# Layout of the resident hi/lo activation buffers: a wider pitch between the eight feature chunks, with the buffers around them shifted accordingly

A Trainium2 kernel in raw Bass, reviewed for correctness before it was run.

## The reference

~~~python
import math
import jax, jax.numpy as jnp
from jax import lax
import numpy as np
D_MODEL = 1024
BATCH = 1
SEQ = 512
DEPTH = 2
MEM_LEN = 256
Q_BLOCK = 128
NSA_Q_BLOCK = 32
N_BUCKETS = 32
MAX_DISTANCE = 128
RMS_EPS = 1e-6
ROPE_THETA = 10000.0
NEG_INF = -1e30
D_FF = 2816
A_HEADS = 8
A_KV = 2
A_GRP = A_HEADS // A_KV
A_DH = 64
CMP_LEN = 32
CMP_STRIDE = 16
SLC_LEN = 64
SLC_TOP = 16
WIN = 512
FORCE_BONUS = 1e3
B_HEADS = 8
B_DH = 64
IDX_HEADS = 8
IDX_DH = 32
IDX_TOPK_MAX = 256
C_HEADS = 8
C_Q_RANK = 256
C_KV_RANK = 128
C_DN = 64
C_DR = 32
C_DV = 64
D_HEADS = 4
D_DH = 64
D_DV = 128
X_HEADS = 4
X_DH = 128
N_BIAS_HEADS = A_HEADS + B_HEADS + D_HEADS
EV_SIZES = (A_HEADS * A_DH, 6 * A_KV * A_DH, 3 * A_HEADS,
            B_HEADS * B_DH, B_DH, B_DH, IDX_HEADS * IDX_DH, IDX_DH, IDX_HEADS)
EV_IN = sum(EV_SIZES)
EV_OUT = A_HEADS * A_DH + B_HEADS * B_DH
OD_SIZES = (C_Q_RANK, C_KV_RANK, C_DR, D_HEADS * 2 * D_DH, D_HEADS * 2 * D_DH, D_HEADS * D_DV)
OD_IN = sum(OD_SIZES)
OD_OUT = C_HEADS * C_DV + D_HEADS * D_DV
kernel_name = 'hybrid_nsa_dsa_mla_diff_macaron_block'
def rmsnorm(x, g):
    x32 = x.astype(jnp.float32)
    y = x32 * lax.rsqrt(jnp.mean(x32 * x32, axis=-1, keepdims=True) + RMS_EPS)
    return (y * g.astype(jnp.float32)).astype(x.dtype)
def swiglu(h, wg, wu, wd):
    return (jax.nn.silu(h @ wg) * (h @ wu)) @ wd
def split_cols(p, sizes):
    return jnp.split(p, [int(c) for c in np.cumsum(sizes)[:-1]], axis=-1)
def masked_softmax(logits, mask):
    p = jax.nn.softmax(jnp.where(mask, logits, NEG_INF), axis=-1)
    return p * mask
def rel_bucket(dist):
    max_exact = N_BUCKETS // 2
    d = jnp.maximum(dist, 0)
    log_ratio = jnp.log(jnp.maximum(d, 1).astype(jnp.float32) / max_exact) / math.log(MAX_DISTANCE / max_exact)
    large = jnp.minimum(max_exact + (log_ratio * (N_BUCKETS - max_exact)).astype(jnp.int32), N_BUCKETS - 1)
    return jnp.where(d < max_exact, d, large)
def rel_bias(dist, tab):
    b = tab.astype(jnp.float32)[rel_bucket(dist)]
    nh = tab.ndim - 1
    return jnp.moveaxis(b, tuple(range(dist.ndim, dist.ndim + nh)), tuple(range(nh)))
def rope(x):
    S = x.shape[1]
    half = x.shape[-1] // 2
    inv = ROPE_THETA ** (-jnp.arange(half, dtype=jnp.float32) / half)
    ang = jnp.arange(S, dtype=jnp.float32)[:, None] * inv[None, :]
    shape = (S,) + (1,) * (x.ndim - 3) + (half,)
    cos, sin = jnp.cos(ang).reshape(shape), jnp.sin(ang).reshape(shape)
    x1 = x[..., :half].astype(jnp.float32)
    x2 = x[..., half:].astype(jnp.float32)
    return jnp.concatenate([x1 * cos - x2 * sin, x1 * sin + x2 * cos], axis=-1).astype(x.dtype)
def blockwise(fn, blk, *q_side):
    B, S = q_side[0].shape[:2]
    n = S // blk
    xs = tuple(jnp.moveaxis(a.reshape((B, n, blk) + a.shape[2:]), 1, 0) for a in q_side)
    out = lax.map(lambda a: fn(a[0], *a[1:]), (jnp.arange(n, dtype=jnp.int32),) + xs)
    return jnp.moveaxis(out, 0, 1).reshape((B, S) + out.shape[3:])
def gather_rows(a, idx):
    return jax.vmap(lambda ai, ii: ai[ii])(a, idx)
def nsa_mixer(q, kv6, gate_logits, tab, cmp_pe, cmp_w):
    B, S = q.shape[:2]
    q = q.reshape(B, S, A_KV, A_GRP, A_DH)
    gate_logits = gate_logits.reshape(B, S, A_KV, A_GRP, 3)
    kv6 = kv6.reshape(B, S, 6, A_KV, A_DH)
    k_c, v_c, k_s, v_s, k_w, v_w = (kv6[:, :, i] for i in range(6))
    tab_g = tab.reshape(N_BUCKETS, A_KV, A_GRP)
    scale = A_DH ** -0.5
    n_cmp = (S - CMP_LEN) // CMP_STRIDE + 1
    cmp_start = jnp.arange(n_cmp) * CMP_STRIDE
    cmp_end = cmp_start + CMP_LEN - 1
    tok = cmp_start[:, None] + jnp.arange(CMP_LEN)[None, :]
    k_cmp = jnp.einsum('bnlgd,lde->bnge', k_c[:, tok] + cmp_pe[0][:, None, :], cmp_w[0])
    v_cmp = jnp.einsum('bnlgd,lde->bnge', v_c[:, tok] + cmp_pe[1][:, None, :], cmp_w[1])
    n_sb = S // SLC_LEN
    n_top = min(SLC_TOP, n_sb)
    sb_start = jnp.arange(n_sb) * SLC_LEN
    overlap = ((cmp_start[:, None] < sb_start[None, :] + SLC_LEN)
               & (cmp_end[:, None] >= sb_start[None, :])).astype(jnp.float32)
    k_sb = k_s.reshape(B, n_sb, SLC_LEN, A_KV, A_DH).transpose(0, 3, 1, 2, 4)
    v_sb = v_s.reshape(B, n_sb, SLC_LEN, A_KV, A_DH).transpose(0, 3, 1, 2, 4)
    k_wp = jnp.pad(k_w, ((0, 0), (WIN, 0), (0, 0), (0, 0)))
    v_wp = jnp.pad(v_w, ((0, 0), (WIN, 0), (0, 0), (0, 0)))
    blk_ids = jnp.arange(n_sb)
    g_ids = jnp.arange(A_KV)[:, None, None]
    def block(qi, qb, gb):
        T = qb.shape[1]
        t = qi * T + jnp.arange(T)
        s_c = (jnp.einsum('btgrd,bngd->bgrtn', qb, k_cmp).astype(jnp.float32) * scale
               + rel_bias(t[:, None] - cmp_end[None, :], tab_g))
        p_c = masked_softmax(s_c, cmp_end[None, :] <= t[:, None])
        o_c = jnp.einsum('bgrtn,bngd->btgrd', p_c.astype(v_cmp.dtype), v_cmp)
        imp = jnp.einsum('bgrtn,nj->bgtj', p_c, overlap)
        cur = (t // SLC_LEN)[:, None]
        forced = (blk_ids == 0) | (blk_ids == cur) | (blk_ids == cur - 1)
        score = jnp.where(blk_ids <= cur, imp + FORCE_BONUS * forced, NEG_INF)
        _, sel = lax.top_k(score, n_top)
        k_sel = jax.vmap(gather_rows)(k_sb, sel).reshape(B, A_KV, T, n_top * SLC_LEN, A_DH)
        v_sel = jax.vmap(gather_rows)(v_sb, sel).reshape(B, A_KV, T, n_top * SLC_LEN, A_DH)
        pos = (sel[..., None] * SLC_LEN + jnp.arange(SLC_LEN)).reshape(B, A_KV, T, n_top * SLC_LEN)
        dist = t[:, None] - pos
        bias_s = jnp.moveaxis(tab_g.astype(jnp.float32)[rel_bucket(dist), g_ids], -1, 2)
        s_s = jnp.einsum('btgrd,bgtkd->bgrtk', qb, k_sel).astype(jnp.float32) * scale + bias_s
        p_s = masked_softmax(s_s, (dist >= 0)[:, :, None])
        o_s = jnp.einsum('bgrtk,bgtkd->btgrd', p_s.astype(v_sel.dtype), v_sel)
        k_win = lax.dynamic_slice_in_dim(k_wp, qi * T, T + WIN, axis=1)
        v_win = lax.dynamic_slice_in_dim(v_wp, qi * T, T + WIN, axis=1)
        s_pos = qi * T - WIN + jnp.arange(T + WIN)
        dist_w = t[:, None] - s_pos[None, :]
        vis_w = (dist_w >= 0) & (dist_w < WIN) & (s_pos[None, :] >= 0)
        s_w = (jnp.einsum('btgrd,bsgd->bgrts', qb, k_win).astype(jnp.float32) * scale
               + rel_bias(dist_w, tab_g))
        p_w = masked_softmax(s_w, vis_w)
        o_w = jnp.einsum('bgrts,bsgd->btgrd', p_w.astype(v_win.dtype), v_win)
        g = jax.nn.sigmoid(gb.astype(jnp.float32))
        o = g[..., 0:1] * o_c + g[..., 1:2] * o_s + g[..., 2:3] * o_w
        return o.astype(qb.dtype)
    out = blockwise(block, NSA_Q_BLOCK, q, gate_logits)
    return out.reshape(B, S, A_HEADS * A_DH)
def dsa_mixer(q, k, v, iq, ik, iw, tab):
    B, S = q.shape[:2]
    k_top = min(IDX_TOPK_MAX, S // 4)
    q = q.reshape(B, S, B_HEADS, B_DH)
    iq = iq.reshape(B, S, IDX_HEADS, IDX_DH)
    scale = B_DH ** -0.5
    key_pos = jnp.arange(S)
    def block(qi, qb, iqb, iwb):
        T = qb.shape[1]
        t = qi * T + jnp.arange(T)
        idx_logit = jax.nn.relu(jnp.einsum('bthd,bsd->bths', iqb, ik).astype(jnp.float32))
        idx_score = jnp.einsum('bth,bths->bts', iwb.astype(jnp.float32), idx_logit)
        idx_score = jnp.where(key_pos[None, :] <= t[:, None], idx_score, NEG_INF)
        _, sel = lax.top_k(idx_score, k_top)
        k_sel = gather_rows(k, sel)
        v_sel = gather_rows(v, sel)
        dist = t[:, None] - sel
        s = (jnp.einsum('bthd,btkd->bhtk', qb, k_sel).astype(jnp.float32) * scale
             + jnp.moveaxis(tab.astype(jnp.float32)[rel_bucket(dist)], -1, 1))
        p = masked_softmax(s, (dist >= 0)[:, None])
        o = jnp.einsum('bhtk,btkd->bthd', p.astype(v_sel.dtype), v_sel)
        return o.reshape(B, T, B_HEADS * B_DH)
    return blockwise(block, Q_BLOCK, q, iq, iw)
def mla_mixer(c_q, c_kv, k_rope, q_norm, kv_norm, w_uq, w_ukv):
    B, S = c_q.shape[:2]
    q = (rmsnorm(c_q, q_norm) @ w_uq).reshape(B, S, C_HEADS, C_DN + C_DR)
    q_nope, q_rope = q[..., :C_DN], rope(q[..., C_DN:])
    kv = (rmsnorm(c_kv, kv_norm) @ w_ukv).reshape(B, S, C_HEADS, C_DN + C_DV)
    k_nope, v = kv[..., :C_DN], kv[..., C_DN:]
    k_r = rope(k_rope)
    scale = (C_DN + C_DR) ** -0.5
    key_pos = jnp.arange(S)
    def block(qi, qn, qr):
        T = qn.shape[1]
        t = qi * T + jnp.arange(T)
        s = (jnp.einsum('bthd,bshd->bhts', qn, k_nope)
             + jnp.einsum('bthd,bsd->bhts', qr, k_r)).astype(jnp.float32) * scale
        p = masked_softmax(s, key_pos[None, :] <= t[:, None])
        o = jnp.einsum('bhts,bshd->bthd', p.astype(v.dtype), v)
        return o.reshape(B, T, C_HEADS * C_DV)
    return blockwise(block, Q_BLOCK, q_nope, q_rope)
def diff_mixer(q, k, v, lam, subln, tab, lam_init):
    B, S = q.shape[:2]
    q = q.reshape(B, S, D_HEADS, 2, D_DH)
    k = k.reshape(B, S, D_HEADS, 2, D_DH)
    v = v.reshape(B, S, D_HEADS, D_DV)
    lam32 = lam.astype(jnp.float32)
    lam_full = jnp.exp(jnp.sum(lam32[0] * lam32[1])) - jnp.exp(jnp.sum(lam32[2] * lam32[3])) + lam_init
    scale = D_DH ** -0.5
    key_pos = jnp.arange(S)
    def block(qi, qb):
        T = qb.shape[1]
        t = qi * T + jnp.arange(T)
        dist = t[:, None] - key_pos[None, :]
        s = jnp.einsum('bthed,bshed->behts', qb, k).astype(jnp.float32) * scale + rel_bias(dist, tab)
        p = masked_softmax(s, dist >= 0)
        a = p[:, 0] - lam_full * p[:, 1]
        o = jnp.einsum('bhts,bshd->bthd', a.astype(v.dtype), v)
        o = rmsnorm(o, subln) * (1.0 - lam_init)
        return o.reshape(B, T, D_HEADS * D_DV)
    return blockwise(block, Q_BLOCK, q)
def mem_xattn(h, m, wq, wkv, wo):
    B, S = h.shape[:2]
    q = (h @ wq).reshape(B, S, X_HEADS, X_DH)
    kv = (m @ wkv).reshape(B, m.shape[1], 2, X_HEADS, X_DH)
    k, v = kv[:, :, 0], kv[:, :, 1]
    s = jnp.einsum('bshd,bmhd->bhsm', q, k).astype(jnp.float32) * X_DH ** -0.5
    p = jax.nn.softmax(s, axis=-1)
    o = jnp.einsum('bhsm,bmhd->bshd', p.astype(v.dtype), v)
    return o.reshape(B, S, X_HEADS * X_DH) @ wo
def even_mixer(h, w_in, w_out, cmp_pe, cmp_w, rel_tab):
    qa, kva, ga, qb, kb, vb, iq, ik, iw = split_cols(h @ w_in, EV_SIZES)
    o_a = nsa_mixer(qa, kva, ga, rel_tab[:, :A_HEADS], cmp_pe, cmp_w)
    o_b = dsa_mixer(qb, kb, vb, iq, ik, iw, rel_tab[:, A_HEADS:A_HEADS + B_HEADS])
    return jnp.concatenate([o_a, o_b], axis=-1) @ w_out
def odd_mixer(h, w_in, w_out, q_norm, kv_norm, w_uq, w_ukv, lam, subln, rel_tab, lam_init):
    c_q, c_kv, k_rope, qd, kd, vd = split_cols(h @ w_in, OD_SIZES)
    o_c = mla_mixer(c_q, c_kv, k_rope, q_norm, kv_norm, w_uq, w_ukv)
    o_d = diff_mixer(qd, kd, vd, lam, subln, rel_tab[:, A_HEADS + B_HEADS:], lam_init)
    return jnp.concatenate([o_c, o_d], axis=-1) @ w_out
def setup_inputs(seed: int = 0) -> dict:
    key = jax.random.key(seed)
    ks = jax.random.split(key, 24)
    n_even = (DEPTH + 1) // 2
    n_odd = DEPTH // 2
    f32 = jnp.float32
    def dense(k, shape, fan_in):
        return jax.random.normal(k, shape, f32) * fan_in ** -0.5
    def gain(k, shape):
        return 1.0 + 0.05 * jax.random.normal(k, shape, f32)
    return {
        'x': jax.random.normal(ks[0], (BATCH, SEQ, D_MODEL), f32),
        'mem': jax.random.normal(ks[1], (BATCH, MEM_LEN, D_MODEL), f32),
        'rel_bias_table': 0.2 * jax.random.normal(ks[2], (N_BUCKETS, N_BIAS_HEADS), f32),
        'norm_pre': gain(ks[3], (DEPTH, 4, D_MODEL)),
        'norm_post': gain(ks[4], (DEPTH, 4, D_MODEL)),
        'mem_norm': gain(ks[5], (DEPTH, D_MODEL)),
        'ffn_wg': dense(ks[6], (DEPTH, 2, D_MODEL, D_FF), D_MODEL),
        'ffn_wu': dense(ks[7], (DEPTH, 2, D_MODEL, D_FF), D_MODEL),
        'ffn_wd': dense(ks[8], (DEPTH, 2, D_FF, D_MODEL), D_FF),
        'ev_w_in': dense(ks[9], (n_even, D_MODEL, EV_IN), D_MODEL),
        'ev_cmp_pe': 0.5 * jax.random.normal(ks[10], (n_even, 2, CMP_LEN, A_DH), f32),
        'ev_cmp_w': dense(ks[11], (n_even, 2, CMP_LEN, A_DH, A_DH), CMP_LEN * A_DH),
        'ev_w_out': dense(ks[12], (n_even, EV_OUT, D_MODEL), EV_OUT),
        'od_w_in': dense(ks[13], (n_odd, D_MODEL, OD_IN), D_MODEL),
        'od_q_norm': gain(ks[14], (n_odd, C_Q_RANK)),
        'od_kv_norm': gain(ks[15], (n_odd, C_KV_RANK)),
        'od_w_uq': dense(ks[16], (n_odd, C_Q_RANK, C_HEADS * (C_DN + C_DR)), C_Q_RANK),
        'od_w_ukv': dense(ks[17], (n_odd, C_KV_RANK, C_HEADS * (C_DN + C_DV)), C_KV_RANK),
        'od_lambda': 0.1 * jax.random.normal(ks[18], (n_odd, 4, D_DH), f32),
        'od_subln': gain(ks[19], (n_odd, D_DV)),
        'od_w_out': dense(ks[20], (n_odd, OD_OUT, D_MODEL), OD_OUT),
        'xa_wq': dense(ks[21], (DEPTH, D_MODEL, X_HEADS * X_DH), D_MODEL),
        'xa_wkv': dense(ks[22], (DEPTH, D_MODEL, 2 * X_HEADS * X_DH), D_MODEL),
        'xa_wo': dense(ks[23], (DEPTH, X_HEADS * X_DH, D_MODEL), X_HEADS * X_DH),
    }
def reference(x, mem, rel_bias_table, norm_pre, norm_post, mem_norm, ffn_wg, ffn_wu, ffn_wd,
              ev_w_in, ev_cmp_pe, ev_cmp_w, ev_w_out, od_w_in, od_q_norm, od_kv_norm, od_w_uq,
              od_w_ukv, od_lambda, od_subln, od_w_out, xa_wq, xa_wkv, xa_wo):
    for i in range(DEPTH):
        g_pre, g_post = norm_pre[i], norm_post[i]
        h = rmsnorm(x, g_pre[0])
        x = x + 0.5 * rmsnorm(swiglu(h, ffn_wg[i, 0], ffn_wu[i, 0], ffn_wd[i, 0]), g_post[0])
        h = rmsnorm(x, g_pre[1])
        if i % 2 == 0:
            e = i // 2
            y = even_mixer(h, ev_w_in[e], ev_w_out[e], ev_cmp_pe[e], ev_cmp_w[e], rel_bias_table)
        else:
            o = i // 2
            lam_init = 0.8 - 0.6 * math.exp(-0.3 * i)
            y = odd_mixer(h, od_w_in[o], od_w_out[o], od_q_norm[o], od_kv_norm[o], od_w_uq[o],
                          od_w_ukv[o], od_lambda[o], od_subln[o], rel_bias_table, lam_init)
        x = x + rmsnorm(y, g_post[1])
        h = rmsnorm(x, g_pre[2])
        m = rmsnorm(mem, mem_norm[i])
        x = x + rmsnorm(mem_xattn(h, m, xa_wq[i], xa_wkv[i], xa_wo[i]), g_post[2])
        h = rmsnorm(x, g_pre[3])
        x = x + 0.5 * rmsnorm(swiglu(h, ffn_wg[i, 1], ffn_wu[i, 1], ffn_wd[i, 1]), g_post[3])
    return x
_drawn_inputs = setup_inputs
def setup_inputs(seed=0):
    import zlib
    import numpy as np
    out = dict(_drawn_inputs(seed))
    spreads = {}
    factors = {'od_q_norm': 8.0, 'od_kv_norm': 3.786, 'od_subln': 14.03}
    for name, (base, spread) in spreads.items():
        noise = np.random.default_rng([zlib.crc32(name.encode()), seed]).standard_normal(out[name].shape)
        drawn = base * np.exp(spread * noise) if base else spread * noise
        out[name] = __import__('jax').numpy.asarray(drawn.astype(out[name].dtype))
    for name, factor in factors.items():
        out[name] = (out[name] * factor).astype(out[name].dtype)
    return out
~~~

## The kernel before

This version passed the check below.

Parts that the change does not touch are left out, as marked.

~~~python
import math
import numpy as np
import concourse.bass as bass
from concourse import mybir
F32, F32R, BF16, I32 = mybir.dt.float32, mybir.dt.float32r, mybir.dt.bfloat16, mybir.dt.int32
ACT, ALU = mybir.ActivationFunctionType, mybir.AluOpType
P = 128
D, T, MEM, DFF, DEPTH = 1024, 512, 256, 2816, 2
KC = D // P
NT = T // P
MT = MEM // P
FC = DFF // P
BUCKETS, MAX_DIST = 32, 128
A_HEADS, B_HEADS, C_HEADS, D_HEADS, X_HEADS = 8, 8, 8, 4, 4
BIAS_HEADS = A_HEADS + B_HEADS + D_HEADS
DH, IDX_HEADS, IDX_DH, TOPK = 64, 8, 32, 128
CMP_LEN, CMP_STRIDE = 32, 16
N_CMP = (T - CMP_LEN) // CMP_STRIDE + 1
GC = 32
DN, DR, DV = 64, 32, 128
EPS = 1e-6
NEG = -1e30
TAKEN = -3e38
LAM_INIT = 0.8 - 0.6 * math.exp(-0.3)
LINE = T + P - 1
LINE_BYTES = 128
RSQRT_SEED = float(0x5F340000)
NEWTON_A, NEWTON_B, HALLEY = 1.5254416, -0.5250442, 0.375
R = 4
HALF = (slice(0, T // 2), slice(T // 2, T))
LAG = (0, 0, 2, 5)
HALVED = {1: (7,), 3: (4, 5, 6, 7), 4: (7,), 5: (7,), 7: (4, 5, 6, 7), 8: (7,)}
POOL_LAST = 5
N_LOGIT, N_PROB, N_PROBT = 3, 5, 3
SCALE_AT, TURN_AT, OUT_AT = 3, 4, 6
DOWN_TILES = (8, 7, 7)
EV_IN, OD_IN = 19, 16
IQ, IK, VG, KB, QB, KCMP, VCMP, KS, VS, KW, VW, QA = 0, 2, 3, 4, 5, 9, 10, 11, 12, 13, 14, 15
CQ, CKV, KR, DQ, DK, DVT = 0, 2, 3, 4, 8, 12
C_ID, C_CAUSAL, C_ROPE, C_END = 0, P, P + T, P + 3 * T
G_PRE, G_POST, G_MEM, G_Q, G_KV, G_SUB = 0, 64, 128, 144, 146, 147
G_END = 148
def plan():
    units, chunks, u, c = {}, {}, 0, 0
    def add(name, nu, nc_):
        nonlocal u, c
        units[name], chunks[name] = u, c
        u, c = u + nu, c + nc_
    def ffn(n):
        add(f"up{n}", 2 * FC, 2 * FC)
        add(f"down{n}", 3 * KC, KC)
    def cross(n):
        add(f"xkv{n}", 2 * X_HEADS, 2 * X_HEADS)
        add(f"xq{n}", X_HEADS, X_HEADS)
        add(f"xo{n}", KC // 2, KC)
    ffn(0)
    add("ev_in", EV_IN, EV_IN)
    add("ev_out", KC, KC)
    cross(0)
    ffn(1)
    ffn(2)
    add("od_in", OD_IN, OD_IN)
    add("uq", 2, C_HEADS)
    add("ukv", 1, 4)
    add("od_out", KC, KC)
    cross(1)
    ffn(3)
    return units, chunks, u
def attention_jobs():
    even = []
    for f in range(A_HEADS // 2):
        for i in range(NT):
            even += [("cmp", f, i), ("slc", f, i), ("win", f, i), ("slc", f + 4, i), ("win", f + 4, i)]
    even += [("dsa", h + e, i) for h in range(0, B_HEADS, 2) for i in range(NT) for e in range(2)]
    diff = [(f"diff{e}", h, i) for h in range(D_HEADS) for i in range(NT) for e in range(2)]
    mla = [("mla", h, i) for h in range(C_HEADS) for i in range(NT)]
    cross = [("x", h, i) for h in range(X_HEADS) for i in range(NT)]
    return [even, cross, diff, mla, cross]
def build(nc, a):
    UNIT, CHUNK, N_UNITS = plan()
    JOBS = attention_jobs()
    JOB0 = [sum(len(j) for j in JOBS[:n]) for n in range(len(JOBS))]
    base = -(-nc.sbuf_base // LINE_BYTES) * LINE_BYTES
    class Region:
        def __init__(self, at):
            self.at = at
        def put(self, name, shape, dt):
            size = int(np.prod(shape[1:])) * (2 if dt == BF16 else 4)
            t = nc.alloc_sbuf_tensor_at(name, shape, dt, offset=self.at)
            self.at += -(-size // LINE_BYTES) * LINE_BYTES
            assert self.at <= nc.sbuf_usable_end, (name, self.at)
            return t
    def view_rows(t):
        return t[:].rearrange("p (i d) -> p i d", i=NT)
    keep = Region(base)
    x = keep.put("x_res", [P, KC, T], F32)
    raw = [keep.put(f"w_raw{j}", [P, KC * P], F32) for j in range(R)]
    w_hi = [keep.put(f"w_hi{j}", [P, KC * P], F32R) for j in range(R)]
    w_lo = [keep.put(f"w_lo{j}", [P, KC * P], F32R) for j in range(R)]
    at_h = keep.at
    h_hi = keep.put("h_hi", [P, KC, T], F32R)
    h_lo = keep.put("h_lo", [P, KC, T], F32R)
    y_ffn = Region(at_h).put("y_ffn", [P, KC, T], F32)
    r_sb = keep.put("r_tok", [P, T], F32)
    sq = [keep.put(f"sq{j}", [P, T], F32) for j in range(2)]
    sq_sum = keep.put("sq_sum", [P, T], F32)
    step = [keep.put(f"step{j}", [P, T], F32) for j in range(2)]
    gains = keep.put("gains", [P, G_END], F32)
    ident = keep.put("ident", [P, P], F32)
    ident_bf = keep.put("ident_bf", [P, P], BF16)
    columns = keep.put("columns", [P, 3], F32)
    ones, zero = columns[:, 0:1], columns[:, 1:2]
    row_ok = columns[:, 2:3]
    rs = keep.put("rsqrt_tmp", [P, 4, 16], F32)
    lam = keep.put("lam", [P, 8], F32)
    neg_max = keep.put("neg_max", [P, 8, 2], F32)
    row_sum = keep.put("row_sum", [P, 8, 2], F32)
    coef = keep.put("coef", [P, 8, 2], F32)
    at_var = keep.at
    m = Region(at_var)
    act_hi = m.put("act_hi", [P, FC, T], F32R)
    act_lo = m.put("act_lo", [P, FC, T], F32R)
    gate = [m.put(f"gate{j}", [P, T], F32) for j in range(2)]
    up = [m.put(f"up{j}", [P, T], F32) for j in range(2)]
    def attention_buffers(m, tag):
        return ([m.put(f"{tag}_logit{j}", [P, T], F32) for j in range(N_LOGIT)],
                [m.put(f"{tag}_prob{j}", [P, T], F32) for j in range(N_PROB)],
                [m.put(f"{tag}_probT{j}", [P, T], F32) for j in range(N_PROBT)])
    m = Region(at_var)
    ev = m.put("ev_proj", [P, EV_IN, T], F32)
    ev_v = m.put("ev_v_rows", [P, 3, NT, P], F32)
    v_pad = [[ev_v[:, 0, :, :], view_rows(step[0])], [ev_v[:, 1, :, :], view_rows(step[1])],
             [ev_v[:, 2, :, :], view_rows(sq[1])]]
    gates = m.put("gates", [P, NT, 3 * A_HEADS], F32)
    kc = m.put("k_cmp", [P, 2 * GC], F32)
    vc = m.put("v_cmp", [P, P], F32)
    cmp_prob = m.put("cmp_prob", [P, 2, NT, 2 * GC], F32)
    at = m.at
    ev_bufs = attention_buffers(m, "ev")
    n = Region(at)
    cmp_w = n.put("cmp_w", [P, 2, CMP_LEN // 2, DH], F32)
    cmp_x = n.put("cmp_x", [P, 2, CMP_LEN // 2, 2, N_CMP], F32)
    vcT = n.put("v_cmpT", [DH, 2, N_CMP], F32)
    ev_causal = n.put("ev_causal", [P, T], F32)
    taken_mask = m.put("sel_mask", [P, NT - 1, T], BF16)
    ev_strip = [m.put(f"ev_strip{j}", [P, T], F32) for j in range(4)]
    cmp_pe = m.put("cmp_pe", [P, 2, CMP_LEN], F32)
    top8 = m.put("top8", [P, NT - 1, 8], F32)
    at = m.at
    n = Region(at + 6144)
    relu = [n.put(f"relu{j}", [P, T], F32) for j in range(2)]
    score = [n.put(f"score{j}", [P, T], F32) for j in range(3)]
    ev_y = Region(at).put("ev_y", [P, KC, T], F32)
    k_st = [[Region(at + 4096 * n + 2048 * p).put(f"k_st{n}_{p}", [P, T], F32R) for p in range(2)] for n in range(4)]
    k_st.append([Region(at_var + 2048 * c).put(f"k_st4_{c}", [P, T], F32R) for c in (KCMP, VCMP)])
    q_st = [Region(at_var + 2048 * j).put(f"q_st{j}", [P, T], F32R) for j in range(4)]
    m = Region(at_var)
    at_od = m.at
    od = m.put("od_proj", [P, OD_IN, T], F32)
    dv = m.put("diff_v", [P, D_HEADS, NT, P], F32)
    od_bufs = attention_buffers(m, "od")
    cq_hi = m.put("cq_hi", [P, 2, T], F32R)
    cq_lo = m.put("cq_lo", [P, 2, T], F32R)
    ckv_hi = m.put("ckv_hi", [P, T], F32R)
    ckv_lo = m.put("ckv_lo", [P, T], F32R)
    at = m.at
    od_strip = [m.put(f"od_strip{j}", [P, T], F32) for j in range(3)]
    n = Region(at)
    od_causal = n.put("od_causal", [P, T], F32)
    rope_t = n.put("rope_table", [P, 2, T], F32)
    rope_x = od_bufs[1][0:4]
    at = m.at
    diff_o = m.put("diff_o", [P, D_HEADS, T], F32)
    diff_sq = m.put("diff_sq", [P, D_HEADS, T], F32)
    od_y = Region(at).put("od_y", [P, KC, T], F32)
    n = Region(at_od)
    mla_v = n.put("mla_v", [P, NT, T], F32)
    mla_q = n.put("mla_q", [P, C_HEADS, T], F32)
    mla_k = n.put("mla_k", [P, C_HEADS, T], F32)
    m = Region(at_var)
    mem_sb = m.put("mem_sb", [P, KC, MEM], F32)
    mem_hi = m.put("mem_hi", [P, KC, MEM], F32R)
    mem_lo = m.put("mem_lo", [P, KC, MEM], F32R)
    r_mem = m.put("r_mem", [P, MEM], F32)
    mem_sq = [m.put(f"mem_sq{j}", [P, MEM], F32) for j in range(2)]
    mem_sum = m.put("mem_sum", [P, MEM], F32)
    xq = m.put("x_q", [P, X_HEADS, T], F32)
    xkv = m.put("x_kv", [P, 2 * X_HEADS, MEM], F32)
    xv = m.put("x_v", [P, X_HEADS, MT, P], F32)
    x_bufs = attention_buffers(m, "x")
    x_y = m.put("x_y", [P, KC, T], F32)
    m = Region(at_var)
    onehot = m.put("onehot", [BUCKETS + 1, LINE + 1], F32)
    table = m.put("table", [BUCKETS + 1, BIAS_HEADS], F32)
    lines = m.put("lines", [BIAS_HEADS, LINE + 1], F32)
    lam_in = m.put("lam_in", [P, 4, DH], F32)
    lam_pr = m.put("lam_pr", [P, 2, DH], F32)
    lines_dram = nc.dram_tensor("bias_lines", [BIAS_HEADS, LINE + 1], F32, kind="Internal").ap()
    line_rows = nc.dram_tensor("bias_line_rows", [BIAS_HEADS, P, LINE + 1], F32, kind="Internal").ap()
    bank = [nc.alloc_psum_tensor(f"bank{b}", [P, 512], F32) for b in range(8)]
    B_STAT, B_RT = 4, 5
    B_T, B_O = (6, 7), (3, 4)
    B_STEP = (6, 7)
    B_SPARE = 7
    scaled_y = [bank[6][:, h] for h in HALF]
    hi_copy = bank[7][:, HALF[0]].bitcast(F32R)
    r_half = (bank[B_RT][:, HALF[0]], bank[B_STAT][:, HALF[1]])
    def bank_of(name, c, half=0):
        kind = name.rstrip("0123")
        if kind in ("up", "ev_in", "od_in") and c == R:
            return B_SPARE
        if kind == "down" and c == KC - 1 and half == 1:
            c -= 1
        return (CHUNK[name] + c) % R
    SQ_SLOTS = [t[:, h] for h in HALF for t in (step[0], step[1], sq[0], sq[1])]
    def sq_slot(i):
        half, c = divmod(i, KC)
        return sq_sum[:, HALF[half]] if c == 0 else SQ_SLOTS[(c - 1 + 7 * half) % 8]
    def post_buf(s, c):
        return (step[0], step[1], sq[0], sq[1])[c - 4] if len(HALVED[s]) > 1 else sq[1]
    B_S = [(0, 1, 2) if n == 3 else (0, 1, 2, 5) for n in range(5)]
    sems = {}
    def sem(name):
        sems.setdefault(name, nc.alloc_semaphore(name))
        return sems[name]
    raw_loaded = [sem(f"raw_loaded{j}") for j in range(R)]
    slot_taken = sem("slot_taken")
    hi_split = sem("hi_split")
    split_done = sem("split_done")
    unit_done = sem("unit_done")
    chunk_out = sem("chunk_out")
    silu_done = sem("silu_done")
    prod_done = sem("prod_done")
    act_hi_done = sem("act_hi_done")
    act_done = sem("act_done")
    sq_done = sem("sq_done")
    sq_added = sem("sq_added")
    pre_added = sem("pre_added")
    stat_done = sem("stat_done")
    rsqrt_done = sem("rsqrt_done")
    r_turned = sem("r_turned")
    r_copied = sem("r_copied")
    x_done = sem("x_done")
    hi_copied = sem("hi_copied")
    half_done = sem("half_done")
    half_copied = sem("half_copied")
    last_sq = sem("last_sq")
    hi_done = sem("hi_done")
    lo_done = sem("lo_done")
    dve_done = sem("dve_done")
    turned = sem("turned")
    rows_done = sem("rows_done")
    mask_done = sem("mask_done")
    krope_done = sem("krope_done")
    k_hi_done = sem("k_hi_done")
    k_lo_pool = sem("k_lo_pool")
    k_lo_done = sem("k_lo_done")
    q_hi_done = sem("q_hi_done")
    q_lo_done = sem("q_lo_done")
    cmp_x_done = sem("cmp_x_done")
    qk_done = sem("qk_done")
    logit_done = sem("logit_done")
    exp_done = sem("exp_done")
    probT_done = sem("probT_done")
    probT_copied = sem("probT_copied")
    pv_done = sem("pv_done")
    coef_done = sem("coef_done")
    scaled = sem("scaled")
    idx_done = sem("idx_done")
    relu_done = sem("relu_done")
    idx_added = sem("idx_added")
    cmp_zero = sem("cmp_zero")
    cmp_done = sem("cmp_done")
    pad_zero = sem("pad_zero")
    gate_exp = sem("gate_exp")
    lam_exp = sem("lam_exp")
    q_nope = sem("q_nope")
    mla_chunk = sem("mla_chunk")
    pool_rope = sem("pool_rope")
    rope_added = sem("rope_added")
    mla_ready = sem("mla_ready")
    diff_out = sem("diff_out")
    sub_sq = sem("sub_sq")
    sub_turned = sem("sub_turned")
    sub_normed = sem("sub_normed")
    sub_hi = sem("sub_hi")
    sub_lo = sem("sub_lo")
    const_in = sem("const_in")
    x_in = [sem(f"x_in{c}") for c in range(KC)]
    start_in = sem("start_in")
    lines_out = sem("lines_out")
    aux_in = sem("aux_in")
    out_done = sem("out_done")
    ones_set = sem("ones_set")
    AUX = {"ev": 48, "mem0": 64, "od": 96, "mem1": 112}
    SQ = {}
    n_sq = n_stat = n_rs = n_rt = n_cp = 0
    for kind, k in [("pre", 0), ("post", 1), ("pre", 1), ("mem", 0), ("post", 2), ("pre", 2), ("post", 3), ("pre", 3),
                    ("post", 4), ("pre", 4), ("post", 5), ("pre", 5), ("cq", 0), ("ckv", 0), ("sub", 0), ("mem", 1),
                    ("post", 6), ("pre", 6), ("post", 7), ("pre", 7), ("post", 8)]:
        SQ[kind, k] = dict(sq=n_sq, stat=n_stat, rs=n_rs, rt=n_rt, cp=n_cp)
        halved = kind in ("pre", "post") and k in HALVED
# ... lines 303 to 314 left out
    PRE_ADD = {s: sum((KC + POOL_LAST - 1 if k in HALVED else KC - 1) for k in range(s)) for s in range(9)}
# ... lines 316 to 330 left out
    V_ROWS = {"vg": 2, "ev_v": 3, "xv0": 10, "dv": 14, "xv1": 18}
    ev_heads = [h for f in range(A_HEADS // 2) for h in (f, f + 4)] + list(range(A_HEADS, A_HEADS + B_HEADS))
    STRIPS = {0: (ev_heads, ev_strip, [sem(f"ev_strip_in{j}") for j in range(4)], 2),
              2: (list(range(A_HEADS + B_HEADS, BIAS_HEADS)), od_strip, [sem(f"od_strip_in{j}") for j in range(3)], 1)}
    EV_POS = {h: k for k, h in enumerate(ev_heads)}
# ... lines 336 to 377 left out
    MEM_SHARES = (range(0, 1), range(1, 3), range(3, 8))
    LAST_UNITS = {"down": 3 * KC, "ev_out": KC, "od_out": KC, "xo": KC // 2}
    OUT_KEY = ["ev_o", "xo0", None, "od_o", "xo1"]
    SUB_AT = 5
    BUFS = [ev_bufs, x_bufs, od_bufs, od_bufs, x_bufs]
    INFO = [[kind_of((p, job)) for job in jobs] for p, jobs in enumerate(JOBS)]
# ... lines 384 to 416 left out
    with nc.Block() as block:
# ... lines 418 to 596 left out
        def _(pe):
# ... lines 598 to 661 left out
            def spare_unit(name):
# ... lines 663 to 665 left out
                for c in range(KC):
                    mm = product(bank_of(name, R), u % R, c, h_hi[:, c, :], h_lo[:, c, :], c == 0, c == KC - 1)
                mm.then_inc(unit_done, 1)
            def pre_norm(s, name):
                key, u0, c0 = ("pre", s), UNIT[name], CHUNK[name]
                for t in range(2 * KC + LAG[-1]):
                    for k in range(R):
# ... lines 673 to 679 left out
                        if i == 0:
                            pe.wait_ge(split_done, u0 + k + 1)
                            pe.wait_ge(chunk_out, c0 if len(HALVED[s]) == 1 and k >= 2 else c0 - R + k + 1)
                        mm = product((c0 + k) % R, (u0 + k) % R, c, h_hi[:, c, HALF[half]], h_lo[:, c, HALF[half]],
                                     c == 0, c == KC - 1, T // 2, T // 2 * half)
                        if i == 2 * KC - 1:
# ... lines 686 to 701 left out
            def pre_norm_by_halves(s, name):
                key, u0, c0 = ("pre", s), UNIT[name], CHUNK[name]
                for half in range(2):
                    for k in range(R):
# ... lines 706 to 708 left out
                        for c in range(4 * half, 4 * half + 4):
                            pe.wait_ge(lo_done, SPLIT[f"pre{s}"] + c + 1)
                            mm = product((c0 + k) % R, (u0 + k) % R, c, h_hi[:, c, :], h_lo[:, c, :], c == 0, c == KC - 1)
                        if half:
                            mm.then_inc(unit_done, 1)
# ... lines 714 to 718 left out
            def first_pre_norm():
                pe.wait_ge(split_done, 1)
                for c in range(KC):
                    pe.wait_ge(lo_done, c + 1)
                    mm = product(0, 0, c, h_hi[:, c, :], h_lo[:, c, :], c == 0, c == KC - 1)
                mm.then_inc(unit_done, 1)
                for k in range(1, R):
# ... lines 726 to 729 left out
                    for c in range(KC):
                        mm = product(k, k, c, h_hi[:, c, :], h_lo[:, c, :], c == 0, c == KC - 1)
                    mm.then_inc(unit_done, 1)
                    if k == 2:
# ... lines 734 to 737 left out
            def ffn(s, f):
                if s:
                    pre_norm(s, f"up{f}")
                else:
                    first_pre_norm()
                chunks(f"up{f}", 2 * FC, R + 1, h_hi, h_lo)
                name = f"down{f}"
                u0, c0 = UNIT[name], CHUNK[name]
# ... lines 746 to 849 left out
            def out_projection(name, s, mem):
                u0, c0 = UNIT[name], CHUNK[name]
                for k in range(KC):
# ... lines 853 to 856 left out
                    if k == R + 1:
                        turn_r(("mem", mem), MT)
                    chunk_of_unit(u0 + k, c0 + k, (u0 + k) % R, (c0 + k) % R, h_hi, h_lo)
                def fill(share):
                    if share == 0:
# ... lines 862 to 867 left out
            def even_mixer(s):
# ... lines 869 to 873 left out
                for k in range((NT - 1) * IDX_HEADS):
# ... lines 875 to 878 left out
                    pe.matmul(bank[banks[k % 3]][:, 0:P * (i + 1)], ev[e:e + IDX_DH, IQ + h // 4, P * i:P * i + P],
                              ev[e:e + IDX_DH, IK, 0:P * (i + 1)], start=True, stop=True).then_inc(idx_done, 1)
                chunks("ev_in", EV_IN - 2, R + 1, h_hi, h_lo)
                pe.wait_ge(relu_done, (NT - 1) * IDX_HEADS)
                pe.wait_ge(rows_done, V_ROWS["vg"] + 1)
# ... lines 884 to 896 left out
                mm.then_inc(cmp_done, 1)
                chunks("ev_in", EV_IN, EV_IN - 2, h_hi, h_lo)
                pe.wait_ge(chunk_out, c0 + EV_IN)
                pe.wait_ge(rows_done, V_ROWS["ev_v"] + 2 + 5)
# ... lines 901 to 905 left out
            def cross(s, n):
# ... lines 907 to 917 left out
                for c in range(R):
                    pe.wait_ge(split_done, u0 + c // 2 + 1)
                    pe.wait_ge(chunk_out, c0 + c - R + 1)
                    for k in range(X_HEADS):
                        mm = product((c0 + c) % R, (u0 + c // 2) % R, X_HEADS * (c % 2) + k, h_hi[:, k, :],
                                     h_lo[:, k, :], k == 0, k == X_HEADS - 1)
                    if c % 2:
                        mm.then_inc(unit_done, 1)
                for half, t in enumerate(HALF):
                    for c in range(R, KC):
# ... lines 928 to 931 left out
                        for k in range(X_HEADS):
                            mm = product(bank_of(f"xo{n}", c), (u0 + c // 2) % R, X_HEADS * (c % 2) + k, h_hi[:, k, t],
                                         h_lo[:, k, t], k == 0, k == X_HEADS - 1, T // 2, T // 2 * half)
                        mm.then_inc(half_done if half == 0 or c % 2 == 0 else unit_done, 1)
                        if half == 1 and c == R:
# ... lines 937 to 939 left out
            def odd_mixer(s):
                pre_norm(s, "od_in")
                c0 = CHUNK["od_in"]
                chunks("od_in", 8, R + 1, h_hi, h_lo)
                pe.wait_ge(sq_done, SQ["cq", 0]["sq"] + 2)
                sums(sq[0], NT, True, False)
                sums(sq[1], NT, False, True).then_inc(stat_done, 1)
                chunks("od_in", 12, 8, h_hi, h_lo)
                turn_r(("cq", 0), NT)
                pe.wait_ge(sq_done, SQ["ckv", 0]["sq"] + 1)
                sums(sq[0], NT, True, True).then_inc(stat_done, 1)
                chunks("od_in", OD_IN, 12, h_hi, h_lo)
                pe.wait_ge(mla_ready, 2)
                turn_r(("ckv", 0), NT)
# ... lines 954 to 1023 left out
        def _(act):
            def pre_norm_parts(s):
# ... lines 1026 to 1030 left out
                for c in range(KC):
# ... lines 1032 to 1035 left out
                    g = G_PRE + KC * s + c
                    act.activation(h_hi[:, c, :], x[:, c, :], ACT.Copy, scale=gains[:, g:g + 1]).then_inc(hi_done, 1)
                    if not late:
                        square(c)
                for c in range(KC if late else 0):
                    square(c)
            def pre_norm_halves(s, name, y):
# ... lines 1043 to 1049 left out
                for i in range(2 * KC):
# ... lines 1051 to 1055 left out
                    act.activation(hi_copy, x[:, c, t], ACT.Copy, scale=gains[:, g:g + 1]).then_inc(hi_copied, 1)
                    act.activation(h_hi[:, c, t], x[:, c, t], ACT.Copy, scale=gains[:, g:g + 1]).then_inc(hi_done, 1)
                    square(i)
                pre_norm_r(s)
# ... lines 1060 to 1128 left out
            def attention(phase, hooks={}):
# ... lines 1130 to 1159 left out
                def output_leaves(s):
# ... lines 1161 to 1166 left out
                    else:
                        rows, chunk = out_rows(phase, f)
                        act.activation(h_hi[rows, chunk, :], src[rows, :], ACT.Copy).then_inc(hi_done, 1)
                for s in range(len(infos) + OUT_AT + 1):
                    if TURN_AT <= s < len(infos) + TURN_AT:
# ... lines 1172 to 1251 left out
            def odd_mixer(s):
# ... lines 1253 to 1283 left out
                def sub_high(h):
                    act.wait_ge(sub_normed, h + 1)
                    act.activation(h_hi[:, 4 + h, :], diff_o[:, h, :], ACT.Copy).then_inc(sub_hi, 1)
                attention(3, hooks={SUB_AT * (h + 1) + 2: lambda h=h: sub_high(h) for h in range(D_HEADS)})
                act.wait_ge(sub_lo, D_HEADS)
# ... lines 1289 to 1319 left out
        def _(dve):
# ... lines 1321 to 1360 left out
            def pre_norm(s, c):
                g = G_PRE + KC * s + c
                dve.wait_ge(hi_done, SPLIT[f"pre{s}"] + c + 1)
                dve.scalar_tensor_tensor(h_lo[:, c, :], x[:, c, :], gains[:, g:g + 1], h_hi[:, c, :].bitcast(F32),
                                         ALU.mult, ALU.subtract).then_inc(lo_done, 1)
            def pre_norm_r(s):
# ... lines 1367 to 1391 left out
            def seam_halves(s, name, y):
# ... lines 1393 to 1397 left out
                B_FROM = 3
# ... lines 1399 to 1420 left out
                def low(i):
                    half, c = divmod(i, KC)
                    t, g = HALF[half], G_PRE + KC * s + c
                    dve.wait_ge(hi_copied, HI0[s] + i + 1)
                    dve.scalar_tensor_tensor(h_lo[:, c, t], x[:, c, t], gains[:, g:g + 1], hi_copy.bitcast(F32),
                                             ALU.mult, ALU.subtract).then_inc(lo_done, 1)
                scaled(0)
# ... lines 1428 to 1501 left out
            def attention(phase, hooks={}):
# ... lines 1503 to 1543 left out
                def low(s):
                    f = infos[s]["out"][0]
                    rows, chunk = out_rows(phase, f)
                    dve.wait_ge(hi_done, SPLIT[OUT_KEY[phase]] + f + 1)
                    dve.tensor_tensor(h_lo[rows, chunk, :], bank[B_O[f % 2]][rows, :], h_hi[rows, chunk, :].bitcast(F32),
                                      ALU.subtract).then_inc(lo_done, 1)
                for s in range(n + OUT_AT + 2):
# ... lines 1551 to 1633 left out
            def odd_mixer(s):
# ... lines 1635 to 1676 left out
                def sub_low(h):
                    dve.wait_ge(sub_hi, h + 1)
                    dve.tensor_tensor(h_lo[:, 4 + h, :], diff_o[:, h, :], h_hi[:, 4 + h, :].bitcast(F32),
                                      ALU.subtract).then_inc(sub_lo, 1)
                hooks = {SUB_AT * (h + 1) + 1: lambda h=h: norm_sub(h) for h in range(D_HEADS)}
# ... lines 1682 to 1744 left out
def kernel(x, mem, rel_bias_table, norm_pre, norm_post, mem_norm, ffn_wg, ffn_wu, ffn_wd,
# ... lines 1746 to 1791 left out
    for name, value in ins.items():
        arrays[f"in_{name}"] = np.ascontiguousarray(value)
        aps[name] = nc.dram_tensor(f"in_{name}", value.shape, F32, kind="ExternalInput").ap()
    aps["out"] = nc.dram_tensor("out", (P, KC, T), F32, kind="ExternalOutput").ap()
# ... lines 1796 to 1800 left out
~~~

## The change

The two float32r operand buffers `h_hi` and `h_lo` get a row pitch of `T + STEP_COLS` columns per chunk instead of exactly 512, so that successive chunks no longer start at power-of-two distances. The allocations are wider, and a slice `[:, :, 0:T]` hands the rest of the kernel a view of the old shape. Every user keeps indexing `[:, c, :]` or `[:, c, HALF[half]]` unchanged, and the later regions move up by 512 bytes per partition.

~~~diff
--- before.py
+++ after.py
@@ -23,8 +23,9 @@
 TAKEN = -3e38
 LAM_INIT = 0.8 - 0.6 * math.exp(-0.3)
 LINE = T + P - 1
 LINE_BYTES = 128
+STEP_COLS = 8
 RSQRT_SEED = float(0x5F340000)
 NEWTON_A, NEWTON_B, HALLEY = 1.5254416, -0.5250442, 0.375
 R = 4
 HALF = (slice(0, T // 2), slice(T // 2, T))
@@ -97,10 +98,10 @@
     raw = [keep.put(f"w_raw{j}", [P, KC * P], F32) for j in range(R)]
     w_hi = [keep.put(f"w_hi{j}", [P, KC * P], F32R) for j in range(R)]
     w_lo = [keep.put(f"w_lo{j}", [P, KC * P], F32R) for j in range(R)]
     at_h = keep.at
-    h_hi = keep.put("h_hi", [P, KC, T], F32R)
-    h_lo = keep.put("h_lo", [P, KC, T], F32R)
+    h_hi = keep.put("h_hi", [P, KC, T + STEP_COLS], F32R)[:, :, 0:T]
+    h_lo = keep.put("h_lo", [P, KC, T + STEP_COLS], F32R)[:, :, 0:T]
     y_ffn = Region(at_h).put("y_ffn", [P, KC, T], F32)
     r_sb = keep.put("r_tok", [P, T], F32)
     sq = [keep.put(f"sq{j}", [P, T], F32) for j in range(2)]
     sq_sum = keep.put("sq_sum", [P, T], F32)
~~~

## The check

The check is the build for the chip, then a run in the instruction-level simulator with its race detector on. The run must end, and the outputs must be finite and agree with the reference within bounds. The ways it can end:

A. it passes
B. a data race: two accesses to the same memory (SBUF, PSUM or DRAM) that nothing orders, a PSUM bank conflict among them
C. a semaphore race: a wait that different increments can meet, or an increment or clear that is not ordered with a wait and can change what the wait sees
D. deadlock or hang: instructions wait on each other for ever, whether the build finds the cycle, the simulator stops, or the run times out
E. NaN or inf turns up in an output or on the way
F. wrong values: finite, but they differ from the reference by more than the check allows
G. a read of memory that was never written or still holds another tile's data, or an access out of bounds
H. the build refuses the kernel: no space, an operand or instruction that the hardware rules do not allow, or a check of the builder such as low-precision accumulation
I. the chip stops the program with an error

## The review, before the run

**Space.** Each buffer grows from 16384 to 8·520·4 = 16640 bytes, which is 130 lines of 128, so alignment holds. The `keep` region becomes 113408 bytes. The largest overlay is the even mixer: 82432 bytes up to `at`, then 16384 for `ev_y`, `k_st` or `score`, giving 98816. The total is 212224 plus the base. The Trainium skill's SBUF page gives about 208 KiB usable, a little more than the 212224 bytes, so it fits if little else is reserved. That is tight but probable.

**Views.** `h_hi` is now an access pattern instead of a tensor handle. Slicing an access pattern again is already done in this file (`ones`), and `.bitcast(F32)` was always applied to a slice. Each `[:, c, :]` is still 512 contiguous columns. The pad columns are never read. `k_st` and `q_st` hang off `at` and `at_var` and move with them.

**Semaphores.** No wait or increment changes, so counts and deadlock behaviour stay as in the passing version.

**Overlays.** `y_ffn = Region(at_h).put("y_ffn", [P, KC, T], F32)` still starts at `at_h` with the old pitch. Before, `y_ffn[c]` and `h_hi[c]` covered the same bytes, column for column. Now, relative to `at_h`:
- `y_ffn[c]` is [2048c, 2048c+2048).
- `h_hi[c]` is [2080c, 2080c+2048).

`h_lo` starts at 16640, past the end of `y_ffn` at 16384, so only `h_hi` matters.

**FFN, up to down.** Writes of `y_ffn` follow the up products that read `h_hi`, because PE issues the down products after them. The shift does no harm there.

**Seam after an FFN.** `HALVED` holds s = 1, 4 and 5, the pre-norms that follow ffn 0, 1 and 2. ACT walks `for i in range(2*KC)`, all chunks of tokens 0–255 first, then 256–511. It writes `h_hi[:, c, t]` once x is ready for that half. DVE scales y half by half into `scaled_y`, two 256-column pieces of bank 6.
- In the first half, `h_hi[c, 0:256]` occupies [2080c, 2080c+1024).
- The second half of `y_ffn[c]` starts at 2048c+1024.
- The overlap is 32c bytes, or 8c columns. At c = 3, the write of `h_hi[3, 232:256]` lands on `y_ffn[3, 256:280]`.

DVE needs that part of y eight trips later, at i = 8+c. By then it holds x·gain instead of the FFN output. With the old pitch the two halves did not meet. Chunk 0 is clean. Chunks 1–6 lose 8, 16, 24, 32, 40 and 48 columns; chunk 7 also does if its y is kept in `y_ffn`.

**Race or plain wrong values.** `hi_copy` is one PSUM buffer. DVE's `low(i)` waits `hi_copied` for i, and ACT issues `hi_copied` for i+1 after writing `h_hi` for i. DVE therefore reaches trip 8+c well after ACT's trip c, and the overwrite precedes the read through semaphores and ACT's program order. The bad read appears ordered, so the race detector probably stays quiet. A race report remains possible if it does not credit that chain or if a hidden line reads y from another engine.

The other new overlap is the second-half write of `h_hi[c]` on the first 32c bytes of `y_ffn[c+1]`. Those bytes were consumed in the first half, so it is harmless.

**Size of the error.** In chunks 1–6, about 21500 residual elements per FFN seam, in tokens 256–303, receive x·gain times the post-norm factor in place of y times that factor. That is an error of the order of x itself. It happens at three seams and spreads through attention keys to later tokens. Everything stays finite, and no tolerance for rounding would cover it.

**Other seams.** s = 2, 3, 6 and 7 take y from `ev_y`, `x_y` and `od_y`, outside the `h` buffers. The final s = 8 writes no `h_hi`.

**Least trusted place:** `y_ffn` laid over `h_hi` with a different chunk pitch, in the seams walked by halves.

A 5%, B 17%, C 1%, D 1%, E 1%, F 67%, G 1%, H 6%, I 1%

Forecast: F

## The result

The version read memory that it had not written, or went out of bounds.

~~~text
RuntimeError: Attempt to read data for sbuf tensor y_ffn_64 (id: 21) accessed memory that's potentially conflicting with
  - h_hi_62 (line 90, 
~~~

## The repair

A later version passed the same check. Against the failing version:

~~~diff
--- before.py
+++ after.py
@@ -95,19 +95,19 @@
         return t[:].rearrange("p (i d) -> p i d", i=NT)
     keep = Region(base)
     x = keep.put("x_res", [P, KC, T], F32)
     raw = [keep.put(f"w_raw{j}", [P, KC * P], F32) for j in range(R)]
     w_hi = [keep.put(f"w_hi{j}", [P, KC * P], F32R) for j in range(R)]
     w_lo = [keep.put(f"w_lo{j}", [P, KC * P], F32R) for j in range(R)]
     at_h = keep.at
     h_hi = keep.put("h_hi", [P, KC, T + STEP_COLS], F32R)[:, :, 0:T]
     h_lo = keep.put("h_lo", [P, KC, T + STEP_COLS], F32R)[:, :, 0:T]
-    y_ffn = Region(at_h).put("y_ffn", [P, KC, T], F32)
+    y_ffn = Region(at_h).put("y_ffn", [P, KC, T + STEP_COLS], F32)[:, :, 0:T]
     r_sb = keep.put("r_tok", [P, T], F32)
     sq = [keep.put(f"sq{j}", [P, T], F32) for j in range(2)]
     sq_sum = keep.put("sq_sum", [P, T], F32)
     step = [keep.put(f"step{j}", [P, T], F32) for j in range(2)]
     gains = keep.put("gains", [P, G_END], F32)
     ident = keep.put("ident", [P, P], F32)
     ident_bf = keep.put("ident_bf", [P, P], BF16)
     columns = keep.put("columns", [P, 3], F32)
     ones, zero = columns[:, 0:1], columns[:, 1:2]
~~~

## Why

**The fault.** Two lines place separate tensors at the same start. In the failing version they no longer agree on the distance between chunks:

- `h_hi = keep.put("h_hi", [P, KC, T + STEP_COLS], F32R)[:, :, 0:T]` has a pitch of 520 · 4 = 2080 bytes.
- `y_ffn = Region(at_h).put("y_ffn", [P, KC, T], F32)` keeps a pitch of 512 · 4 = 2048 bytes.

Before the change, `y_ffn[c, t]` and `h_hi[c, t]` were the same bytes. The seam after an FFN depended on this. `pre_norm_halves` walks `for i in range(2 * KC)`, with all chunks of `HALF[0]` first and then all chunks of `HALF[1]`. Writing the first half of `h_hi[c]` could only replace the first half of `y_ffn[c]`, which had already been used. The second half stayed intact until its turn.

**The arithmetic after the change**, in bytes from `at_h`:

- `h_hi[c, 0:256]` covers [2080c, 2080c + 1024).
- `y_ffn[c, 256:512]` covers [2048c + 1024, 2048c + 2048).
- They share 32c bytes, which is 8c columns.

Chunk 0 is clean. For chunk 1, the write of `h_hi[1, 248:256]` lands on `y_ffn[1, 256:264]`. For chunk 6 it covers 48 columns. When the second half of the seam reads that part of y, the bytes were last written as `h_hi`. The simulator refuses this read through one tensor of bytes that belong to another, which is the message: a read of `y_ffn_64` conflicting with `h_hi_62`.

By line count, "line 90" of the failing version is `t = nc.alloc_sbuf_tensor_at(name, shape, dt, offset=self.at)`. Every `put` call goes through it, so it names the allocation, not the write.

**The repair.** One line changes: `y_ffn = Region(at_h).put("y_ffn", [P, KC, T + STEP_COLS], F32)[:, :, 0:T]`.

- The widened shape gives `y_ffn` the 2080-byte pitch, so `y_ffn[c, t]` and `h_hi[c, t]` coincide again and the two halves of a chunk are disjoint.
- The slice only keeps the shape the users expect.
- The whole tensor is 16640 bytes, the size of `h_hi`, so it ends where `h_lo` starts.

This cures the fault. The bytes that the seam reads are no longer overwritten before they are read, and the check itself is as strict as before. The repaired kernel still overlays `y_ffn` on `h_hi` and passes, so the overlay alone was not what the tool refused. The other lines in the hunk are context. The widened `h_hi` and `h_lo` stay as they were.

**Not settled.** The message is cut off and names no instruction, engine, chunk or seam. The first refused read is most likely in the first halved seam, s = 1, in its second half. The lines of the seam that read y are left out. Whether chunk 7 is read from `y_ffn` at all is open too.

## On a chip

Yes, by the arithmetic of the code: the second half of the seam would read x times gain, as rounded into `h_hi`, in place of FFN output in 8 to 48 columns of chunks 1 to 6, and in 56 of chunk 7 if its y is read from `y_ffn`, and give finite wrong values. Nothing shown suggests that the chip tracks which tensor owns a byte, so it would raise no error; no chip run is shown.

## The review in hindsight

The review found the cause exactly: the unchanged pitch of `y_ffn` over the widened `h_hi`, the seams walked by halves, and the 32c bytes of overlap. It named that as the least trusted place, and the repair changes just that line. It chose F, however, and gave G 1%.

The step that went wrong is the one from cause to symptom: "The bad read appears ordered, so the race detector probably stays quiet." From there it went to "Everything stays finite" and a comparison failure at the end. It assumed that an ordered read of overwritten bytes runs on unremarked. It weighed the race detector only, and not the separate rule that the simulator refuses a read of bytes that still belong to another tensor.

The code showed that the rule applies. `put` calls `nc.alloc_sbuf_tensor_at` once per name, so `h_hi` and `y_ffn` are two tensors over one range. The review's own example, `h_hi[3, 232:256]` landing on `y_ffn[3, 256:280]`, is a write under one name followed by a read under the other. Such a read stops the run long before any output is compared.

Its space estimate and its clearance of the semaphores fit the result: the repaired version keeps the same footprint and the same waits, and it passed.

## What to carry to other kernels

When the pitch or padding of a buffer changes, list every tensor whose byte range overlaps it, whatever offset it starts at, and recompute which bytes of each coincide, index by index. An overlay that is safe because two layouts agree element for element can break when only one of them is widened, even if both still fit and start at the same address. Where two separately allocated tensors share bytes, a read through one name of bytes last written through the other can stop this simulator as a read of foreign data, even when semaphores order the two.
